# A change to a kernel

A Trainium2 kernel in Tile. Each change is traced through the code before it is run; then its result is given, and at the end why.

## The inputs

From the reference program:

~~~python
D_MODEL = 1024
BATCH = 1
SEQ = 512
DEPTH = 2
N_A = DEPTH // 2
N_B = DEPTH - N_A
N_HEADS = 16
HEAD_DIM = D_MODEL // N_HEADS
CONV_W = 31
FFN_DIM = 2816
FFN_CONV_W = 3
PLE_DIM = 256
Q_BLOCK = 128
LN_EPS = 1e-5
DN_ALPHA = (2.0 * DEPTH) ** 0.25
DN_BETA = (8.0 * DEPTH) ** -0.25
DEPTH_2 = 1
HEAD_DIM_2 = 64
ROPE_DIM = HEAD_DIM_2 // 4
ROPE_THETA = 500000.0
DIFF_HEADS = 4
DIFF_V_DIM = 2 * HEAD_DIM_2
NSA_HEADS = 8
NSA_KV_HEADS = 2
NSA_GROUP = NSA_HEADS // NSA_KV_HEADS
N_BRANCH = 3
CMP_BLOCK = 32
CMP_STRIDE = 16
CMP_HIDDEN = 4 * HEAD_DIM_2
SEL_BLOCK = 64
SEL_TOP_N = 16
WINDOW = 512
D_FF = 2816
SEL_Q_CHUNK = 64
MIX_WIDTH = DIFF_HEADS * DIFF_V_DIM + NSA_HEADS * HEAD_DIM_2
IN_SIZES = (DIFF_HEADS * 2 * HEAD_DIM_2, DIFF_HEADS * 2 * HEAD_DIM_2, DIFF_HEADS * DIFF_V_DIM,
            NSA_HEADS * HEAD_DIM_2) + (NSA_KV_HEADS * HEAD_DIM_2,) * 6 + (NSA_HEADS * N_BRANCH,)
IN_WIDTH = sum(IN_SIZES)
EPS = 1e-6
NEG_INF = -1e30
FORCE_SCORE = 1e9
def setup_inputs(seed=0):
    out = dict(first_inputs(seed))
    for name, value in second_inputs(seed + 1).items():
        if name != "x":
            out[name + "_2"] = value
    return out
def setup_inputs(seed=0):
    import zlib
    import numpy as np
    out = dict(_drawn_inputs(seed))
    spreads = {}
    factors = {'a_pw1_b': 4.302,
     'a_ln_g': 4.801,
     'a_ln_b': 4.452,
     'ffn_conv_b': 6.452,
     'lambda_k2_2': 40.875,
     'cmp_pe_k_2': 25.554,
     'a_pw2_b': 3.458}
    for name, (base, spread) in spreads.items():
        noise = np.random.default_rng([zlib.crc32(name.encode()), seed]).standard_normal(out[name].shape)
        drawn = base * np.exp(spread * noise) if base else spread * noise
        out[name] = jnp.asarray(drawn.astype(out[name].dtype))
    for name, factor in factors.items():
        out[name] = (out[name] * factor).astype(out[name].dtype)
    return out
~~~

## The kernel

This version passes the check below. Parts that the changes do not touch are left out, as marked.

~~~python
import math
from contextlib import ExitStack, contextmanager
import numpy as np
import concourse.bass as bass
import concourse.tile as tile
from concourse import mybir
from concourse.masks import make_identity
from concourse._compat import with_exitstack
F32 = mybir.dt.float32
F32R = mybir.dt.float32r
BF16 = mybir.dt.bfloat16
AF = mybir.ActivationFunctionType
OP = mybir.AluOpType
AX = mybir.AxisListType
P = 128
S = 512
D = 1024
F = 2816
ND = D // P
WCOLS = 4 * 264
NW = 4
# ... lines 22 to 29 stand in the diff
CPRIO = 50
KROWS = {"wv0": ((0, 4), (4, 8)), "wv1": ((0, 4), (4, 8)), "wvs": ((0, 3), (3, 6), (6, 8))}
SCALE = 0.125
ON_POOL = (0, 1, 2)
NF = F // P
CONV_W = 31
# ... lines 36 to 38 left out
A = (0, 256)
B = (256, 512)
# ... lines 41 to 43 left out
    at = 0
# ... lines 45 to 57 left out
def body(ctx: ExitStack, tc: tile.TileContext, ins, outs, stop=99):
# ... lines 59 to 61 left out
    wst = ctx.enter_context(tc.tile_pool(name="wst", bufs=3))
    wsp = ctx.enter_context(tc.tile_pool(name="wsp", bufs=NW))
    resp = ctx.enter_context(tc.tile_pool(name="res", bufs=1))
    tmp = ctx.enter_context(tc.tile_pool(name="tmp", bufs=2))
# ... lines 66 to 69 left out
    Pools.aux, Pools.mm = (ctx.enter_context(tc.tile_pool(name=f"ps_{t}", bufs=2, space=PSUM)) for t in ("aux", "mm"))
    @contextmanager
    def banks(**kinds):
        with ExitStack() as es:
            for t, n in kinds.items():
                setattr(Pools, t, es.enter_context(tc.tile_pool(name=f"ps_{t}", bufs=n, space=PSUM, reuse_waits="tile")))
# ... lines 76 to 85 left out
    def more_weights(n):
        with tc.tile_pool(name="wx", bufs=n, reuse_waits="tile") as Pools.more:
# ... lines 88 to 91 left out
    def dense():
        Pools.mturn = 0
        with banks(mx=4), tc.tile_pool(name="nrm", bufs=2, reuse_waits="tile") as Pools.nrm:
            yield
    def sbuf(name):
        return tc.tile_pool(name=name, bufs=1, reuse_waits="tile")
# ... lines 98 to 103 left out
    def wstage(src, nk=8, gain=None):
        w = wst.tile([P, WCOLS], F32, name="w", tag="w")
        n = nk * src.shape[-1]
        nc.sync.dma_start(w[:, :n].rearrange("p (k b) -> p k b", k=nk), src)
        if gain is not None:
            b = src.shape[-1]
            nc.gpsimd.tensor_mul(w[:, :n].rearrange("p (k b) -> p k b", k=nk), w[:, :n].rearrange("p (k b) -> p k b", k=nk),
                                 gain.unsqueeze(2).to_broadcast([P, nk, b]))
        return w[:, :n]
    def wsplit(w, nk=8, eng=None, place=None):
        n = w.shape[-1]
        if place:
            h, l = place
        else:
            pool = wsp if Pools.turn % (NW + Pools.extra) < NW else Pools.more
            Pools.turn += 1
            h = pool.tile([P, WCOLS], F32R, name="wh", tag="wh")
            l = pool.tile([P, WCOLS], F32R, name="wl", tag="wl")
        nc.scalar.activation(h[:, :n], w, AF.Copy)
        (eng or nc.vector).tensor_sub(l[:, :n], w, h[:, :n])
        return tuple(t[:, :n].rearrange("p (k b) -> p k b", k=nk) for t in (h, l))
    def wload(src, nk=8, eng=None):
        w = wstage(src, nk)
        with tc.high_priority(offset=WPRIO):
            return wsplit(w, nk, eng)
    def gemm(acc, w, xs, c=FULL, k0=0, start=True, stop=True):
# ... lines 130 to 140 left out
    def split(dst, src, c=FULL, eng=None):
# ... lines 142 to 174 left out
    class LayerNorm:
# ... lines 176 to 180 left out
        def add(self, m):
            y = self.ys[m][:, self.s]
            if self.n == 0:
                with tc.high_priority(offset=PRIO):
                    self.shift(y)
            nc.vector.tensor_sub(y, y, self.cs)
            self.more(m, y)
# ... lines 188 to 208 left out
        def finish(self):
# ... lines 210 to 213 left out
            mq = tmp.tile([P, 4], F32, name="mq", tag="mq")
# ... lines 215 to 226 left out
            self.bc = tmp.tile([P, 2, 256], F32, name="bc", tag="bc")
# ... lines 228 to 233 left out
    class RMSNorm:
# ... lines 235 to 238 left out
        def add(self, m):
            y = self.ys[m][:, self.s]
            if self.n == 0:
                nc.scalar.activation(self.s2, y, AF.Square)
            else:
                sq = Pools.nrm.tile([P, 256], F32, name="sq", tag="sq")
                nc.scalar.activation(sq, y, AF.Square)
                self.eng.tensor_add(self.s2, self.s2, sq)
            self.n += 1
# ... lines 248 to 254 left out
        st = tmp.tile([P, 4], F32, name="st", tag="st")
# ... lines 256 to 268 left out
    def rms_to_res(rn, g, after):
        bc = tmp.tile([P, 256], F32, name="rb", tag="bc")
# ... lines 271 to 278 left out
    class Rows:
        bc, by = None, None
# ... lines 281 to 290 left out
            Rows.bc = resp.tile([P, S], F32, name="rows", tag="rows")
# ... lines 292 to 299 left out
        with tc.high_priority(offset=LATE if rn.c is B else 0):
# ... lines 301 to 312 left out
        with tc.high_priority(offset=LATE2 if ln.c is B else 0):
            Rows.by[ln.c] = nx.finish(Rows.bc[:, ln.s])
    def tail(src, xs, evac, norm, after, nk=8, lag=8):
# ... lines 316 to 342 left out
    def conformer():
# ... lines 344 to 347 left out
        with more_weights(1), sbuf("conv") as cp, sbuf("convy") as yp_:
# ... lines 349 to 375 left out
            def conv_pe_parts(m):
# ... lines 377 to 387 left out
                for k0 in range(0, CONV_W, 4):
                    nk = min(4, CONV_W - k0)
                    ds.append([cp.tile([P, 4, P], F32R, name=t, tag=t, bufs=8) for t in ("dh", "dl")])
                    for dst, src in zip(ds[-1], (whr.bitcast(F32), wlo)):
                        nc.gpsimd.affine_select(
                            out=dst[:, :nk], in_=src[:, k0:k0 + nk].unsqueeze(2).to_broadcast([P, nk, P]),
                            pattern=[[0, nk], [-1, P]], compare_op=OP.is_equal, fill=0.0,
# ... lines 395 to 443 left out
    def conformer_out():
        def evac(m, ps, c):
            c = slice(*c)
            nc.vector.tensor_add(res[m][:, c], res[m][:, c], ps[:, c])
        tail(lambda m: ins["pw2"][m], xs, evac, lambda c: LayerNorm(res, c),
             lambda ln: ln_to_x(ln, "mix_g0", "mix_b0"))
    def ffn(i, after):
        with ExitStack() as es:
            fp = es.enter_context(sbuf("ffn"))
# ... lines 453 to 477 left out
            def up(f, c=FULL, st=None):
                st = {} if st is None else st
                if not st:
                    st["w"] = wload(ins["gate"][i, f]), wload(ins["up"][i, f])
                    st["last"] = fp.tile([P, 2], F32, name="last", tag="last", bufs=HEAD) if c is A else None
                    hs[f] = (fp.tile([P, S], F32R, name="hh", tag="hh", bufs=10),
                             fp.tile([P, S], F32R, name="hl", tag="hl", bufs=10))
# ... lines 485 to 500 left out
            def evac(m, ps, c):
                c = slice(*c)
                nc.vector.tensor_add(res[m][:, c], res[m][:, c], ps[:, c])
# ... lines 504 to 517 left out
    def sticks():
        with more_weights(2), sbuf("att") as ap:
# ... lines 520 to 553 left out
            def values(m, jjs=(0, 1), st=None):
                st = {} if st is None else st
                if not st:
                    st["w"] = [wload(ins["wv"][m // 2, h], 4) for h in range(2)]
                    vv[m] = vv[m + 1] = ap.tile([P, 4, 2, 256], F32R, name="vst", tag="vst", bufs=2)
                for jj in jjs:
                    pv = mmps("pv")
                    for j2 in range(2):
                        j = 2 * jj + j2
                        js = slice(j * P, (j + 1) * P)
                        o = pv[:, j2 * 256:(j2 + 1) * 256]
                        for k in range(ND):
                            wh, wl = (t[:, k % 4, :] for t in st["w"][k // 4])
                            xh, xl = xs[k]
                            nc.tensor.matmul(o, xh[:, js], wh, start=k == 0, stop=False)
                            nc.tensor.matmul(o, xh[:, js], wl, start=False, stop=False)
                            nc.tensor.matmul(o, xl[:, js], wh, start=False, stop=k == ND - 1)
                    src = pv.rearrange("p (j a b d) -> p j a b d", j=2, a=2, b=2)
                    dst = vv[m][:, 2 * jj:2 * jj + 2]
                    for b, h0, l0 in ((0, 0, 64), (1, 192, 128)):
                        hi, lo = dst[:, :, :, h0:h0 + 64], dst[:, :, :, l0:l0 + 64]
                        nc.scalar.activation(hi, src[:, :, :, b], AF.Copy)
                        nc.vector.tensor_sub(lo, src[:, :, :, b], hi)
                return st
# ... lines 578 to 581 left out
            def head(m, b):
                rows = slice(64 * b, 64 * b + 64)
                (qh, ql), (kh, kl) = ((h[rows], l[rows]) for h, l in qk[m])
                zs, Ls = [], {}
                for u, n in zip(UNITS, WIDTH):
                    z = bank("mm" if m >= ZM and UNITS.index(u) in ZN else "z", "z")
                    for j, at, q0 in u:
                        js = slice(j * P, (j + 1) * P)
# ... lines 590 to 606 left out
                pav = auxps("pav")
                nmm = 0
                for u, n, z in zip(UNITS, WIDTH, zs):
                    for j, at, q0 in u:
                        for j2 in range(3, j - 1, -1):
                            lh, ll, at2, q2 = Ls[j2]
# ... lines 613 to 637 left out
            for m in range(ND):
# ... lines 639 to 641 left out
                if m + 2 < ND:
                    project(m + 2)
                    if m % 2 == 0:
                        values(m + 2)
            for m in range(ND):
                x = tmp.tile([P, S], F32, name="x", tag="ct")
                nc.vector.tensor_add(x, xs[m][0], xs[m][1])
                split(xs[m], os_[m])
                nc.scalar.activation(res[m], x, AF.Copy, scale=ALPHA)
    def sticks_out(after):
        def evac(m, ps, c):
            c = slice(*c)
            nc.vector.tensor_add(res[m][:, c], res[m][:, c], ps[:, c])
# ... lines 655 to 662 stand in the diff
                s = slice(*c)
                if not st:
                    st["w"] = wload(ins[f"{n}_gate"][f]), wload(ins[f"{n}_up"][f])
                    hs[f] = (fp.tile([P, S], F32R, name="hh", tag="hh", bufs=9),
                             fp.tile([P, S], F32R, name="hl", tag="hl", bufs=9))
# ... lines 668 to 670 left out
                ct = tmp.tile([P, S], F32, name="ct", tag="ct")[:, :c[1] - c[0]]
# ... lines 672 to 682 left out
            for k0, k1 in ((0, 6), (6, 14)):
# ... lines 684 to 686 left out
                for m in range(ND):
                    po = mmps("po")
                    gemm(po, wload(ins[f"{n}_down"][m][:, k0:k1], k1 - k0), [hs[k] for k in range(k0, k1)])
                    if k0 == 0:
                        nc.scalar.activation(acc[m], po, AF.Copy)
                    else:
                        nc.vector.tensor_add(acc[m], acc[m], po)
            while f < NF:
                up(f)
                f += 1
            def evac(m, ps, c):
                c = slice(*c)
                nc.vector.tensor_add(acc[m][:, c], acc[m][:, c], ps[:, c])
# ... lines 700 to 716 stand in the diff
            nc.vector.tensor_copy(cmask, cmaskf)
            identb = lp.tile([P, P], BF16, name="identb")
            nc.vector.tensor_copy(identb, ident)
            negf = tmp.tile([P, P], F32, name="negf", tag="bc")
            nc.gpsimd.memset(negf, 0.0)
            nc.gpsimd.affine_select(out=negf, in_=negf, pattern=[[-1, P]], compare_op=OP.is_ge, fill=-1e30,
                                    base=0, channel_multiplier=1)
            negb = lp.tile([P, P], BF16, name="negb")
# ... lines 725 to 740 left out
            gates = mp.tile([P, 4, 24], F32, name="gates")
# ... lines 742 to 749 left out
            class Stream:
                waiting = []
                done = set()
                @staticmethod
                def later(gen, n=1):
                    Stream.waiting.append([n, gen])
                @staticmethod
                def tick(flush=False):
                    for item in list(Stream.waiting):
                        item[0] -= 1
                        if item[0] <= 0 or flush:
                            try:
# ... lines 762 to 785 stand in the diff
                specs.append((src, nk, gain, place))
# ... lines 787 to 795 stand in the diff
                n = c[1] - c[0]
                r = mp.tile([P, S], F32, name="r", tag="r", bufs=RB)[:, :n]
                u = swapped[rotate_steps.turn % SW][:, :n]
                rotate_steps.turn += 1
                nc.scalar.activation(r, ps[:, s], AF.Copy)
                for h in range(0, P, 64):
                    nc.scalar.dma_start(u[h:h + 8], r[h + 8:h + 16])
# ... lines 803 to 812 stand in the diff
                else:
                    nc.vector.scalar_tensor_tensor(dst[1][:, s], t, sc, dst[0][:, s], op0=OP.mult, op1=OP.subtract)
                Stream.done.add(name)
            rotate_steps.turn = 0
            def feat(b, dst, name=None, sc=1.0, cs=(A, B), kind="mm", evac=None):
                w = use(b)
                ps = bank(kind, "pf")
                for c in cs:
                    for k in (0, 4):
                        gemm(ps, w, xs[k:k + 4], c, k, start=k == 0, stop=k == 4)
                        yield 1.31
                c = (cs[0][0], cs[-1][1])
                Stream.later(evac(ps) if evac else rotate_steps(ps, dst, c, sc, name))
            def rows(bs, evac, js=range(4), g0=None, kind="mm", name=None):
                ws = [tuple(t[:, k] for t in w) for w in map(use, bs) for k in range(w[0].shape[1])]
                n = ws[0][0].shape[-1]
                def out(j, pv, last):
                    r = Rows.by[A if j < 2 else B][:, j % 2:j % 2 + 1]
                    if g0 is not None:
                        nc.scalar.activation(gates[:, j, g0:g0 + n - 256], pv[:, 256:n], AF.Copy, scale=r)
                    evac(j, pv, r)
                    if last:
                        Stream.done.add(name)
                    return
                    yield
                for j in js:
                    pv = bank(kind, "pv")
                    t = slice(j * P, (j + 1) * P)
                    o = pv[:, :n]
                    for k in range(ND):
                        wh, wl = ws[k]
                        xh, xl = xs[k]
                        nc.tensor.matmul(o, xh[:, t], wh, start=k == 0, stop=False)
                        nc.tensor.matmul(o, xh[:, t], wl, start=False, stop=False)
                        nc.tensor.matmul(o, xl[:, t], wh, start=False, stop=k == ND - 1)
                        if k % 4 == 3:
                            yield 1.31
                    Stream.later(out(j, pv, j == js[-1]))
# ... lines 851 to 857 left out
            class Softmax:
# ... lines 859 to 861 left out
                def unit(self, u, n):
# ... lines 863 to 868 left out
                    for i, at in u:
                        w = max((i + 1) * P, 256)
                        qs = slice(i * P, (i + 1) * P)
# ... lines 872 to 887 left out
                def units(self):
                    return [lambda u=u, n=n: self.unit(u, n) for u, n in zip(QUNITS, QWIDTH)]
# ... lines 890 to 893 left out
                def scale(self):
# ... lines 895 to 901 left out
            class Turned:
                turn = 0
# ... lines 904 to 907 left out
                def turn_unit(self, u, n):
                    zt = bank("zt", "zt")
# ... lines 910 to 918 left out
                    else:
                        ah, al = (lp2.tile([P, S], F32R, name=a, tag=a, bufs=AH) for a in ("ah", "al"))
                        w = slice(0, n)
                    nc.scalar.activation(ah[:, w], zt[:, w], AF.Copy)
                    nc.vector.tensor_sub(al[:, w], zt[:, w], ah[:, w])
                    self.out[u] = (ah, al)
                def times_values(self, u):
                    ah, al = self.out[u]
                    for j, at, q0 in u:
                        self.products(j, q0, ah[:, at:at + S - q0], al[:, at:at + S - q0])
                def steps(self):
# ... lines 930 to 939 stand in the diff
                def evac(j, pv, r):
# ... lines 941 to 960 stand in the diff
                    nc.gpsimd.memset(xp[:, :, 256:264], 0.0)
                    xr = tmp.tile([P, S], F32, name="xr", tag="ct")
                    nc.vector.tensor_mul(xr, ps, Rows.bc)
                    yield 1
                    for g in range(2):
                        src = xr[64 * g:64 * g + 64].rearrange("p (n two) -> p two n", two=2)
                        for par in range(2):
# ... lines 968 to 974 stand in the diff
                hls = {}
                def offset(k0):
                    st = tmp.tile([P, 4, 64], F32, name="st", tag="sg")
                    hl = lp2.tile([P, 4, 2, 64], F32R, name="sthl", tag="sthl", bufs=1)
                    for k in range(4):
                        nc.vector.tensor_scalar(st[:, k].rearrange("p (g c) -> p g c", g=2),
                                                xp[:, :, k0 + k:k0 + k + 249:8], pe[:, i, k0 + k:k0 + k + 1], None, op0=OP.add)
                    nc.scalar.activation(hl[:, :, 0], st, AF.Copy)
# ... lines 983 to 985 left out
                for k0 in range(0, 16, 4):
# ... lines 987 to 989 left out
                    for k in range(4):
                        lhs = hls[k0][:, k].rearrange("p a b -> p (a b)")
                        nc.tensor.matmul(ph[:, :256], lhs, wh[:, k], start=k0 + k == 0, stop=False)
                        nc.tensor.matmul(ph[:, :256], lhs, wl[:, k], start=False, stop=k0 + k == 15)
                    yield 0.87
                def rest():
                    hid = tmp.tile([P, 256], F32, name="hid", tag="ct")
                    nc.scalar.activation(hid, ph[:, :256], AF.Copy)
                    yield 1
                    pf = auxps("pf")
                    for f in range(2):
# ... lines 1001 to 1009 stand in the diff
                            nc.tensor.matmul(po[:, :64], w2[:, f], ge[:, f], start=f == 0, stop=f == 1)
# ... lines 1011 to 1017 stand in the diff
                                                 po[64 * g:64 * g + 64, 32 * g:32 * g + 32], AF.Copy)
                        nc.scalar.activation(kcd[0], kf, AF.Copy)
                        nc.vector.tensor_sub(kcd[1], kf, kcd[0])
                    else:
                        for g in range(2):
                            rw = slice(32 * g, 32 * g + 32)
                            h0 = 64 * g
                            nc.scalar.activation(vcd[rw, g, h0:h0 + 64], po[rw, :64], AF.Copy)
                            nc.vector.tensor_sub(vcd[rw, g, 64 - h0:128 - h0], po[rw, :64], vcd[rw, g, h0:h0 + 64])
# ... lines 1027 to 1029 left out
            def compressed(q, t, out):
# ... lines 1031 to 1047 left out
                nc.vector.tensor_mul(sc, sc, cmask[:, 1].unsqueeze(2).to_broadcast([P, 4, 2, 32]))
                sm = tmp.tile([P, 8], F32, name="csm", tag="csm")
                nc.vector.tensor_reduce(sm, flat, axis=AX.X, op=OP.add)
                nc.vector.tensor_scalar_max(sm, sm, 0.5)
                nc.vector.reciprocal(sm, sm)
                nc.vector.tensor_mul(sm.rearrange("p (i g) -> p i g", g=2), sm.rearrange("p (i g) -> p i g", g=2),
                                     gates[:, :, t:t + 5:4])
                nc.vector.tensor_mul(flat, flat, sm.unsqueeze(2).to_broadcast([P, 8, 32]))
                yield 1
# ... lines 1057 to 1067 stand in the diff
                    r1 = p1.factors()
                    nc.vector.tensor_scalar_mul(r1, r1, nlam)
                    p1.scale()
                    for u, a, b in zip(QUNITS, p0.parts, p1.parts):
                        for i, at in u:
                            s = slice(at, at + (i + 1) * P)
                            nc.vector.scalar_tensor_tensor(a[:, s], a[:, s], r0[:, i:i + 1], b[:, s],
# ... lines 1075 to 1081 stand in the diff
                        for w, a in ((vh, ah), (vh, al), (vl, ah)):
                            nc.tensor.matmul(pav[:, q0:], w[:, j, hs], a, start=n[0] == 0, stop=n[0] == 11,
                                             skip_group_check=True)
                            n[0] += 1
                    def norm():
                        o = os_[h]
                        nc.scalar.activation(o, pav, AF.Copy)
                        sq = tmp.tile([P, S], F32, name="osq", tag="ct")
                        nc.scalar.activation(sq, o, AF.Square)
                        yield 1
                        rs = rms_sums(sq, 4, 0)
                        yield 2
                        bc = tmp.tile([P, S], F32, name="obc", tag="bc")
                        rms_spread(rs, 4, bc)
                        yield 1
                        nc.vector.tensor_mul(o, o, bc)
# ... lines 1098 to 1106 stand in the diff
                    p.scale()
# ... lines 1108 to 1118 stand in the diff
                        if br == 1:
                            return
                        while not st["pc"]:
                            Stream.tick()
                        nc.tensor.matmul(pav, vcd[:, g], st["pc"][0], start=False, stop=True, skip_group_check=True)
                        def out():
                            rw, orow = slice(64 * g, 64 * g + 64), slice(64 - 64 * g, 128 - 64 * g)
                            other = tmp.tile([P, S], F32, name="other", tag="bc")
                            nc.scalar.activation(other[rw], pav[orow], AF.Copy)
                            nc.vector.tensor_add(os_[4 + t][rw], pav[rw], other[rw])
                            Stream.done.add(f"n{t}{g}")
                            return
# ... lines 1131 to 1252 stand in the diff
                x = tmp.tile([P, S], F32, name="x", tag="ct")
                (nc.vector if m == 7 else nc.gpsimd).tensor_add(x, xs[m][0], xs[m][1])
                split(xs[m], os_[m], eng=nc.vector if m > 5 else nc.gpsimd)
                nc.scalar.activation(res[m], x, AF.Copy)
    def mixer_out(after):
        with sbuf("mixo") as mp:
            acc = [mp.tile([P, S], F32, name=f"acc{m}", tag=f"acc{m}") for m in range(ND)]
            def evac(m, ps, c):
                c = slice(*c)
                nc.scalar.activation(acc[m][:, c], ps[:, c], AF.Copy)
# ... lines 1263 to 1288 left out
    with banks(zt=2, z=2):
# ... lines 1290 to 1310 left out
def layout(a):
# ... lines 1312 to 1318 left out
    for _, src, how in VECS:
# ... lines 1320 to 1332 left out
    for name, src in (("gate", "ffn_w_gate"), ("up", "ffn_w_up"), ("down", "ffn_w_down"),
                      ("pleg", "ple_w_gate"), ("plep", "ple_w_proj")):
        o[name] = np.stack([blocks(a[src][i]) for i in range(2)])
    o["wq"], o["wk"], o["wo"] = blocks(a["b_wq"][0]), blocks(a["kv_wk"]), blocks(a["b_wo"][0])
    o["wv"] = np.ascontiguousarray(
        a["kv_wv"].reshape(2, 4, P, 4, 256).transpose(3, 0, 2, 1, 4))
    for n, src in (("f1", "ff1"), ("f2", "ff2")):
        for t in ("gate", "up", "down"):
            o[f"{n}_{t}"] = blocks(a[f"{src}_w_{t}_2"][0])
    w = a["w_in_2"][0]
    dq, dk, dv, nq, kc, vc, ks, vs, kw, vw, gl = np.split(
        w, np.cumsum([512, 512, 512, 512, 128, 128, 128, 128, 128, 128]), axis=1)
    nq = nq.reshape(D, 2, 4, 64).transpose(0, 2, 1, 3).reshape(D, 512)
# ... lines 1346 to 1352 stand in the diff
    wo = a["w_out_2"][0]
    o["wout"] = blocks(np.concatenate(
        [wo[:512], wo[512:].reshape(2, 4, 64, D).transpose(1, 0, 2, 3).reshape(512, D)], axis=0))
    o["lam"] = np.ascontiguousarray(np.concatenate(
        [a[f"lambda_{n}_2"] for n in ("q1", "q2", "k1", "k2")], axis=0).T)
    o["pe"] = np.ascontiguousarray(np.stack(
        [a[f"cmp_pe_{n}_2"][0].reshape(16, P).T for n in "kv"], axis=1))
    o["cw1"] = np.ascontiguousarray(np.stack(
# ... lines 1361 to 1366 left out
    rope = np.zeros((P, 2, S), np.float32)
# ... lines 1368 to 1378 left out
def kernel(**inputs):
# ... lines 1380 to 1383 left out
    ins = {
# ... lines 1385 to 1393 left out
~~~

## The check

Each version is built for the chip and then run in the instruction-level simulator with its race detector on. The run must end, and the outputs must be finite and agree with the reference within bounds. A version can fail by a data race, a semaphore race, a deadlock, NaN or inf, wrong values, a read of memory that it has not written, or a refusal by the build. The simulator fills memory that was never written with NaN and refuses most reads of bytes that still belong to an earlier tile. Tile gives a tile its slot at its first write; tiles of one tag take their slots in the order in which the code first writes them, while other ready work may be reordered; a deadlock over slots is found when the kernel is built.

## Change 1, to the kernel above

~~~diff
--- before.py
+++ after.py
@@ -22,8 +22,14 @@
 HEAD = 4
 PRIO = 600
 LK, AH, PB, RB, SW = 1, 3, 3, 2, 2
-LOAD_AHEAD, SPLIT_AHEAD, SPARE = 3, 2, True
-US = (14.0, 8.0, 8.0, 4.0, 4.0, 4.0, 4.0, 2.0)
+LOAD_AHEAD, SPLIT_AHEAD = 3, 2
+GPRIO, APRIO = 400, 0
+FIRST, Y1, Y2 = 6, 3, 2
+US = 4.4
+GELU = -2 * math.sqrt(2 / math.pi)
+PATTERNS = {4: "zzfuufzuufuzfufu", 7: "zzfuufzuufzufzufuzfz", 0: "uufufuufuu"}
+ORDER = ("n00", "n01", "n10", "n11", "t0", "n20", "n21", "t1", "n30", "t2", "n31", "t3")
+REST = ("t0", "v0", "q0 free", "q2", "t0 free", "t1", "q1 free", "q3", "t1 free", "t2", "v0 free", "v1", "t2 free", "t3")
 WPRIO = 400
 ZM, ZN, QB = 7, (1,), 3
 LATE, LATE2 = 0, 0
@@ -655,8 +661,8 @@
         tail(lambda m: ins["wo"][m], xs, evac, lambda c: LayerNorm(res, c), after)
     def swiglu(n, after):
         with ExitStack() as es:
-            fp = es.enter_context(sbuf("swi"))
-            acc = [fp.tile([P, S], F32, name=f"acc{m}", tag=f"acc{m}") for m in range(ND)]
+            ap, fp = (es.enter_context(sbuf(t)) for t in ("acc", "swi"))
+            acc = [ap.tile([P, S], F32, name=f"acc{m}", tag=f"acc{m}") for m in range(ND)]
             hs = {}
             def up(f, c=FULL, st=None):
                 st = {} if st is None else st
@@ -700,17 +706,20 @@
             tail(lambda m: ins[f"{n}_down"][m][:, 14:22], [hs[k] for k in range(14, 22)], evac,
                  lambda c: RMSNorm(acc, c), after)
     def mixer():
-        with sbuf("mixa") as lp, sbuf("mixb") as mp, sbuf("mixc") as lp2, sbuf("mixd") as vp:
+        with sbuf("mixa") as lp, sbuf("mixb") as mp, sbuf("mixq") as mq, sbuf("mixc") as lp2, sbuf("mixd") as vp:
             last_keys = [tuple(lp.tile([P, S], F32R, name=f"z{t}{i}", tag=f"z{t}{i}") for t in "hl") for i in range(LK)]
             os_ = res
             mgain = vec[:, VEC["mpre"]:VEC["mpre"] + ND]
             rope = mp.tile([P, 2, S], F32, name="rope")
             nc.sync.dma_start(rope, ins["rope"])
-            for s in (slice(*A), slice(*B)):
-                nc.vector.tensor_mul(rope[:, :, s], rope[:, :, s], Rows.bc[:, s].unsqueeze(1).to_broadcast([P, 2, 256]))
             swapped = [mp.tile([P, S], F32, name=f"sw{i}", tag=f"sw{i}") for i in range(SW)]
-            for t in swapped:
-                nc.gpsimd.memset(t, 0.0)
+            with tc.high_priority(offset=GPRIO):
+                for t in swapped:
+                    nc.gpsimd.memset(t, 0.0)
+            for c in (A, B):
+                with tc.high_priority(offset=GPRIO if c is A else 0):
+                    s = slice(*c)
+                    nc.vector.tensor_mul(rope[:, :, s], rope[:, :, s], Rows.bc[:, s].unsqueeze(1).to_broadcast([P, 2, 256]))
             cmaskf = tmp.tile([P, 2, 4, 32], F32, name="cmaskf", tag="sg")
             nc.sync.dma_start(cmaskf, ins["cmask"])
             cmask = lp.tile([P, 2, 4, 32], BF16, name="cmask")
@@ -762,24 +771,32 @@
                                 item[0] = next(item[1])
                             except StopIteration:
                                 Stream.waiting.remove(item)
+            def step():
+                if fill.wait and fill.wait not in Stream.done:
+                    return False
+                fill.wait = None
+                x = next(fill.gen, None)
+                if x is None:
+                    return False
+                if isinstance(x, str):
+                    fill.wait = x
+                    return step()
+                fill.debt -= x
+                return True
             def fill(us):
                 fill.debt += us
                 Stream.tick()
-                while fill.debt > 0:
-                    try:
-                        fill.debt -= next(fill.gen)
-                    except StopIteration:
-                        fill.debt = 0
-                        break
+                while fill.debt > 0 and step():
                     Stream.tick()
-            fill.debt = 0.0
+                fill.debt = min(fill.debt, 2.0)
+            fill.debt, fill.wait = 0.0, None
             def need(*names):
+                n = 0
                 while not all(n in Stream.done for n in names):
-                    try:
-                        fill.debt -= next(fill.gen)
-                        Stream.tick()
-                    except StopIteration:
-                        Stream.tick(True)
+                    step()
+                    Stream.tick()
+                    n += 1
+                    assert n < 1000, names
             specs = []
             loaded, ready = [], []
             def plan(src, nk=8, gain=None, place=None):
@@ -787,9 +804,11 @@
                 return len(specs) - 1
             def use(i):
                 for n in range(len(loaded), min(i + 1 + LOAD_AHEAD, len(specs))):
-                    loaded.append(wstage(*specs[n][:3]))
+                    with tc.high_priority(offset=GPRIO if n < FIRST else 0):
+                        loaded.append(wstage(*specs[n][:3]))
                 for n in range(len(ready), min(i + 1 + SPLIT_AHEAD, len(specs))):
-                    ready.append(wsplit(loaded[n], specs[n][1], place=specs[n][3]))
+                    with tc.high_priority(offset=WPRIO if n < FIRST else 0):
+                        ready.append(wsplit(loaded[n], specs[n][1], place=specs[n][3]))
                 return ready[i]
             def rotate_steps(ps, dst, c, sc, name=None):
                 s = slice(*c)
@@ -803,10 +822,10 @@
                     nc.scalar.dma_start(u[h + 8:h + 16], r[h:h + 8])
                 t = tmp.tile([P, S], F32, name="t", tag="ct")[:, :n]
                 nc.vector.tensor_mul(t, ps[:, s], rope[:, 0, s])
-                yield 2
+                yield Y1
                 nc.gpsimd.tensor_mul(u, u, rope[:, 1, s])
                 nc.gpsimd.tensor_add(t, t, u)
-                yield 1
+                yield Y2
                 nc.scalar.activation(dst[0][:, s], t, AF.Copy, scale=sc)
                 if sc == 1.0:
                     nc.vector.tensor_sub(dst[1][:, s], t, dst[0][:, s])
@@ -930,10 +949,10 @@
                     t = [lambda u=u, n=n: self.turn_unit(u, n) for u, n in zip(UNITS, KWIDTH)]
                     m = [lambda u=u: self.times_values(u) for u in UNITS]
                     return t, m
-            def pair(h, l, bufs):
-                return tuple(mp.tile([P, S], F32R, name=n, tag=n, bufs=bufs) for n in (h, l))
-            def values(of):
-                return tuple(vp.tile([P, 4 * 256], F32R, name=n + of, tag=n + of)[:, :].rearrange("p (j d) -> p j d", j=4)
+            def pair(h, l, bufs, pool=mp):
+                return tuple(pool.tile([P, S], F32R, name=n, tag=n, bufs=bufs) for n in (h, l))
+            def values():
+                return tuple(vp.tile([P, 4 * 256], F32R, name=n, tag=n).rearrange("p (j d) -> p j d", j=4)
                              for n in ("vh", "vl"))
             def diff_value(vd):
                 vh, vl = vd
@@ -941,20 +960,19 @@
                     nc.scalar.activation(vh[:, j], pv[:, :256], AF.Copy, scale=r)
                     nc.vector.scalar_tensor_tensor(vl[:, j], pv[:, :256], r, vh[:, j], op0=OP.mult, op1=OP.subtract)
                 return evac
-            def nsa_value(vn):
-                vs = [t.rearrange("p j (g d) -> p j g d", g=2) for t in vn]
-                def evac(j, pv, r):
-                    for b, t in enumerate(vs):
-                        for g, h0 in ((0, 0), (1, 64)):
-                            src = pv[:, b * P + g * 64:b * P + g * 64 + 64]
-                            hi, lo = t[:, j, g, h0:h0 + 64], t[:, j, g, 64 - h0:128 - h0]
-                            nc.scalar.activation(hi, src, AF.Copy, scale=r)
-                            nc.vector.scalar_tensor_tensor(lo, src, r, hi, op0=OP.mult, op1=OP.subtract)
-                    if j == 3:
-                        nc.scalar.activation(gates, gates, AF.Sigmoid)
-                return vs, evac
+            def nsa_value(j, pv, r):
+                src = pv[:, :256].rearrange("p (b g d) -> p b g d", b=2, g=2)
+                hi, lo = vn[:, j, :, 0:4:3], vn[:, j, :, 1:3]
+                nc.scalar.activation(hi, src, AF.Copy, scale=r)
+                for b in range(2):
+                    nc.vector.scalar_tensor_tensor(lo[:, b], src[:, b], r, hi[:, b], op0=OP.mult, op1=OP.subtract)
+                if j == 3:
+                    nc.vector.tensor_scalar(gates, gates, -1.0, 80.0, op0=OP.mult, op1=OP.min)
+                    nc.scalar.activation(gates, gates, AF.Exp)
+                    nc.vector.tensor_scalar(gates, gates, 1.0, None, op0=OP.add)
+                    nc.vector.reciprocal(gates, gates)
             def compress(i, b, bw):
-                w2 = tmp.tile([P, 2, P], F32, name="w2", tag="w2", bufs=1)
+                w2 = lp.tile([P, 2, P], F32, name="w2", tag="w2")
                 nc.sync.dma_start(w2, ins["cw2"][i])
                 xp = lp2.tile([P, 528], F32, name="xp", tag="xp").rearrange("p (g n) -> p g n", g=2)
                 def evac(ps):
@@ -968,7 +986,6 @@
                             nc.scalar.activation(xp[64 * par:64 * par + 64, g, :256], src[:, par], AF.Copy)
                     Stream.done.add(f"x{i}")
                 yield from feat(b, None, evac=evac)
-                yield from compress.between[i]()
                 while f"x{i}" not in Stream.done:
                     Stream.tick()
                 ph = mmps("ph")
@@ -1001,9 +1018,20 @@
                         for h in range(2):
                             nc.tensor.matmul(pf[:, f * 64:f * 64 + 64], hid[:, f * P:(f + 1) * P],
                                              ident[:, h * 64:h * 64 + 64], start=h == 0, stop=h == 1)
-                    ge = tmp.tile([P, 2, 64], F32, name="ge", tag="ge", bufs=1)
-                    nc.scalar.activation(ge, pf[:, :P].rearrange("p (f c) -> p f c", f=2), AF.Gelu_apprx_tanh)
-                    yield 2
+                    ge, gx = (tmp.tile([P, P], F32, name=n, tag=n, bufs=1) for n in ("ge", "gx"))
+                    nc.scalar.activation(gx, pf[:, :P], AF.Square)
+                    nc.vector.tensor_scalar(gx, gx, 0.044715 * GELU, GELU, op0=OP.mult, op1=OP.add)
+                    nc.scalar.activation(ge, pf[:, :P], AF.Copy)
+                    yield 1
+                    nc.vector.tensor_mul(gx, gx, ge)
+                    nc.vector.tensor_scalar(gx, gx, 80.0, None, op0=OP.min)
+                    nc.scalar.activation(gx, gx, AF.Exp)
+                    yield 1
+                    nc.vector.tensor_scalar(gx, gx, 1.0, None, op0=OP.add)
+                    nc.vector.reciprocal(gx, gx)
+                    nc.vector.tensor_mul(ge, ge, gx)
+                    ge = ge.rearrange("p (f c) -> p f c", f=2)
+                    yield 1
                     po = auxps("po")
                     for f in range(2):
                         if i == 0:
@@ -1011,7 +1039,7 @@
                         else:
                             nc.tensor.matmul(po[:64, :64], ge[:, f], w2[:, f, :64], start=f == 0, stop=f == 1)
                     if i == 0:
-                        kf = tmp.tile([P, 64], F32, name="kf", tag="ge", bufs=1)
+                        kf = tmp.tile([P, 64], F32, name="kf", tag="gx", bufs=1)
                         nc.gpsimd.memset(kf, 0.0)
                         for g in range(2):
                             nc.scalar.activation(kf[64 * g:64 * g + 64, 32 * g:32 * g + 32],
@@ -1057,11 +1085,12 @@
                 zt = bank("zt", "zt")
                 for i in range(4):
                     nc.tensor.transpose(zt[:64, i * P:(i + 1) * P], sc[:, i].rearrange("p a b -> p (a b)"), ident)
-                pc = lp2.tile([P, S], F32R, name="pc", tag="pc", bufs=2)
+                pc = lp.tile([P, S], F32R, name="pc", tag="pc")
                 nc.scalar.activation(pc[:64], zt[:64], AF.Copy)
                 nc.vector.tensor_sub(pc[64:], zt[:64], pc[:64])
                 out.append(pc)
-            def diff_job(h, st):
+            def diff_job(h):
+                st = tiles[h]
                 p0, p1 = (Softmax(st["q"], st["k"], slice(64 * i, 64 * i + 64)) for i in range(2))
                 def combine():
                     r0 = p0.factors()
@@ -1075,7 +1104,7 @@
                                                            op0=OP.mult, op1=OP.add)
                 def use_():
                     hs = slice(h % 2 * P, (h % 2 + 1) * P)
-                    vh, vl = st["v"]
+                    vh, vl = vd[h // 2]
                     pav = auxps("pav")
                     n = [0]
                     def products(j, q0, ah, al):
@@ -1098,9 +1127,9 @@
                         nc.vector.tensor_scalar_mul(o, o, sub8)
                         Stream.done.add(f"o{h}")
                     return Turned(p0, products), lambda: Stream.later(norm())
-                return p0.units() + p1.units() + [combine], use_
+                return p0.units() + p1.units() + [combine], (use_, f"v{h // 2}", f"v{h // 2} free" if h % 2 else None)
             def nsa_job(t, g, br, st):
-                p = Softmax(st["q"], st["k"][br], slice(64 * g, 64 * g + 64))
+                p = Softmax(qs[t], (None, ks, kw)[br], slice(64 * g, 64 * g + 64))
                 def scale():
                     r = p.factors()
                     nc.vector.tensor_mul(r, r, gates[:, :, 8 * br + t + 4 * g])
@@ -1108,11 +1137,11 @@
                 def use_():
                     if br == 1:
                         st["pav"] = auxps("pav")
-                    pav, vt = st["pav"], st["v"][br]
+                    pav = st["pav"]
                     n = [0]
                     def products(j, q0, ah, al):
                         for a in (ah, al):
-                            nc.tensor.matmul(pav[:, q0:], vt[:, j, g], a, start=br == 1 and n[0] == 0, stop=False,
+                            nc.tensor.matmul(pav[:, q0:], vn[:, j, br - 1, 2 * g:2 * g + 2], a, start=br == 1 and n[0] == 0, stop=False,
                                              skip_group_check=True)
                             n[0] += 1
                     def end():
@@ -1131,122 +1160,98 @@
                             yield
                         Stream.later(out())
                     return Turned(p, products), end
-                return p.units() + [scale], use_
-            def weave(job, prev, us):
-                make, use_ = job if job else ([], None)
+                return p.units() + [scale], (use_, "vs256", None)
+            def weave(job, prev, us, mark=None):
+                make, use_ = job
+                using, after = [], None
                 if prev:
-                    t, end = prev()
+                    need(prev[1])
+                    t, end = prev[0]()
                     turn, times = t.steps()
-                    using = [turn[0], turn[1], times[0], turn[2], times[1], times[2], end]
-                else:
-                    using = []
-                n = max(len(make), len(using), 1)
-                im = iu = 0
-                for i in range(n):
-                    while im < len(make) * (i + 1) // n:
-                        make[im]()
-                        im += 1
-                    fill(us / n)
-                    while iu < len(using) * (i + 1) // n:
-                        using[iu]()
-                        iu += 1
+                    using, after = [turn[0], turn[1], times[0], turn[2], times[1], times[2], end], prev[2]
+                pattern = PATTERNS[len(make)]
+                for c in pattern:
+                    if c == "f":
+                        fill(us / pattern.count("f"))
+                    elif c == "z":
+                        make.pop(0)()
+                        if len(make) == 1:
+                            Stream.done.add(mark)
+                    elif using:
+                        using.pop(0)()
+                        if not using:
+                            Stream.done.add(after)
+                assert not make and not using
                 return use_
             win = ins["win"]
-            dq, dk, dv = pair("dqh", "dql", 1), pair("dkh", "dkl", 1), values("d")
-            vn = values("n")
-            ks, kw = pair("ksh", "ksl", 1), pair("kwh", "kwl", 1)
-            spare = [None, None]
-            if SPARE:
-                spare = [tuple(vp.tile([P, 2 * S + 256], F32R, name="p", tag="p", bufs=PB) for _ in range(2)),
-                         tuple(vp.tile([P, 4 * 256], F32R, name=n + "n", tag=n + "n") for n in ("vh", "vl"))]
-            def plan_rows(name):
-                return [plan(ins[f"{name}{h}"], k1 - k0, mgain[:, k0:k1]) for h, (k0, k1) in enumerate(KROWS[name])]
-            bq, bk = plan(win[0], gain=mgain), plan(win[4], gain=mgain)
-            bv = plan_rows("wv0")
-            bks, bkw = (plan(win[14 + i], gain=mgain, place=spare[i]) for i in range(2))
+            vn = vp.tile([P, 4, 2, 4, 64], F32R, name="vn")
+            ks, kw = pair("ksh", "ksl", 1, mq), pair("kwh", "kwl", 1, mq)
+            spare = [tuple(vp.tile([P, 2 * S + 256], F32R, name="p", tag="p", bufs=PB) for _ in range(2)),
+                     tuple(vp.tile([P, 4 * 256], F32R, name=n, tag=n) for n in ("vh", "vl"))]
+            def plan_rows(name, places=(None,) * 3):
+                return [plan(ins[f"{name}{h}"], k1 - k0, mgain[:, k0:k1], p)
+                        for (h, (k0, k1)), p in zip(enumerate(KROWS[name]), places)]
+            qs = {0: pair("qh", "ql", 2, mq)}
+            bqs, bks, bkw = {0: plan(win[8], gain=mgain)}, plan(win[14], gain=mgain), plan(win[15], gain=mgain)
+            bvs = plan_rows("wvs", [None] + spare)
             def firsts(c, js):
-                yield from feat(bq, dq, "t0q" + str(c[0]), SCALE, (c,), "zt")
-                yield from feat(bk, dk, "t0k" + str(c[0]), 1.0, (c,), "zt")
-                yield from rows(bv, diff_value(dv), js, 0, "z", "v0" + str(c[0]))
-                yield from feat(bks, ks, "ks" + str(c[0]), 1.0, (c,))
+                yield from feat(bqs[0], qs[0], "q0" + str(c[0]), SCALE, (c,), "zt")
+                yield from feat(bks, ks, "ks" + str(c[0]), 1.0, (c,), "zt")
                 yield from feat(bkw, kw, "kw" + str(c[0]), 1.0, (c,))
+                yield from rows(bvs, nsa_value, js, 0, "z", "vs" + str(c[0]))
             run(firsts(A, (0, 1)))
-            bvs = plan_rows("wvs")
-            bq0 = plan(win[8], gain=mgain)
-            bkc = plan(win[12], gain=mgain)
-            cw = [None, None]
-            cw[0] = [plan(ins["cw1"][0, n], 4) for n in range(4)]
-            bvc = plan(win[13], gain=mgain)
-            cw[1] = [plan(ins["cw1"][1, n], 4) for n in range(4)]
-            bt, bqn = {}, {0: bq0}
-            for t in range(1, 4):
-                bt[t] = plan(win[t], gain=mgain), plan(win[4 + t], gain=mgain)
-                bqn[t] = plan(win[8 + t], gain=mgain)
-                if t == 1:
-                    bv1 = plan_rows("wv1")
-            vs, nsa_evac = nsa_value(vn)
-            qs, dv1 = {}, [None]
-            tiles = {}
-            def nothing():
-                return
-                yield
-            compress.between = {0: nothing, 1: nothing}
+            bc, cw = {}, {}
+            for i in range(2):
+                bc[i] = plan(win[12 + i], gain=mgain)
+                cw[i] = [plan(ins["cw1"][i, n], 4) for n in range(4)]
+            bqs[1] = plan(win[9], gain=mgain)
+            bt, bv = {}, {}
+            for n in REST:
+                if n[0] == "q":
+                    bqs[int(n[1])] = plan(win[8 + int(n[1])], gain=mgain)
+                elif n[0] == "t":
+                    bt[int(n[1])] = [plan(win[i + int(n[1])], gain=mgain) for i in (0, 4)]
+                elif n[0] == "v":
+                    bv[int(n[1])] = plan_rows(f"wv{n[1]}")
+            vd, tiles = {}, {}
             def query(t):
-                qs[t] = pair("qh", "ql", 2)
-                yield from feat(bqn[t], qs[t], f"q{t}", SCALE)
+                qs[t] = pair("qh", "ql", 2, mq)
+                yield from feat(bqs[t], qs[t], f"q{t}", SCALE)
             def diff_qk(h):
                 tiles[h] = {"q": pair("dqh", "dql", 1), "k": pair("dkh", "dkl", 1)}
                 yield from feat(bt[h][0], tiles[h]["q"], f"t{h}q", SCALE)
                 yield from feat(bt[h][1], tiles[h]["k"], f"t{h}k")
+            def diff_v(i):
+                vd[i] = values()
+                yield from rows(bv[i], diff_value(vd[i]), name=f"v{i}")
             def products():
                 yield from firsts(B, (2, 3))
-                yield from rows(bvs, nsa_evac, g0=8, name="vs")
-                yield from query(0)
-                yield from compress(0, bkc, cw[0][0])
-                yield from compress(1, bvc, cw[1][0])
-                yield from diff_qk(1)
+                for i in range(2):
+                    yield from compress(i, bc[i], cw[i][0])
                 yield from query(1)
-                dv1[0] = values("d")
-                yield from rows(bv1, diff_value(dv1[0]), name="v1")
-                for t in (2, 3):
-                    yield from diff_qk(t)
-                    yield from query(t)
+                for n in REST:
+                    if len(n) > 2:
+                        yield n
+                    else:
+                        yield from {"q": query, "t": diff_qk, "v": diff_v}[n[0]](int(n[1]))
             fill.gen = products()
-            need("t0q256", "t0k256")
-            tiles[0] = {"q": dq, "k": dk}
-            prev = None
-            def add(job, us, *names):
-                nonlocal prev
-                need(*names)
-                prev = weave(job, prev, us)
-            def diff(h, us):
-                need(*((f"t{h}q", f"t{h}k") if h else ("t0q256", "t0k256")))
-                if h < 2:
-                    need("v0256")
-                    tiles[h]["v"] = dv
+            prev, pcs = None, {}
+            for n in ORDER:
+                if n[0] == "t":
+                    h = int(n[1])
+                    need(f"t{h}q", f"t{h}k")
+                    prev = weave(diff_job(h), prev, 2 * US, f"t{h} free")
                 else:
-                    need("v1")
-                    tiles[h]["v"] = dv1[0]
-                add(diff_job(h, tiles[h]), us)
-            def nsa(t, us):
-                need(f"q{t}", "ks256", "kw256", "vs")
-                pc = []
-                for g in range(2):
-                    st = {"q": qs[t], "k": {1: ks, 2: kw}, "v": {1: vs[0], 2: vs[1]}, "pc": pc}
-                    add(nsa_job(t, g, 1, st), us)
+                    t, g = int(n[1]), int(n[2])
+                    need(*((f"q{t}",) if t else ("q00", "q0256")), "ks0", "ks256")
+                    st = {"pc": pcs.setdefault(t, [])}
+                    prev = weave(nsa_job(t, g, 1, st), prev, US)
                     if g == 0:
                         need("c0", "c1")
-                        Stream.later(compressed(qs[t], t, pc))
-                    add(nsa_job(t, g, 2, st), us)
-            diff(0, US[0])
-            nsa(0, US[1])
-            diff(1, US[2])
-            nsa(1, US[3])
-            diff(2, US[4])
-            nsa(2, US[5])
-            diff(3, US[6])
-            nsa(3, US[7])
-            add(None, 0.0)
+                        Stream.later(compressed(qs[t], t, st["pc"]))
+                    need("kw0", "kw256")
+                    prev = weave(nsa_job(t, g, 2, st), prev, US, f"q{t} free" if g else None)
+            weave(([], None), prev, 0.0)
             while Stream.waiting:
                 Stream.tick()
             for m in range(ND):
@@ -1346,7 +1351,7 @@
     o["win"] = blocks(np.concatenate([dq, dk, nq, kc, vc, ks, kw], axis=1))
     gl = gl.reshape(D, 8, 3)
     gl = gl.transpose(0, 2, 1).reshape(D, 24)
-    for name, x in (("wv0", (dv[:, :256], gl[:, :8])), ("wv1", (dv[:, 256:],)), ("wvs", (vs, vw, gl[:, 8:]))):
+    for name, x in (("wv0", (dv[:, :256],)), ("wv1", (dv[:, 256:],)), ("wvs", (vs, vw, gl))):
         x = np.concatenate(x, axis=1).reshape(ND, P, -1).transpose(1, 0, 2)
         for h, (k0, k1) in enumerate(KROWS[name]):
             o[f"{name}{h}"] = np.ascontiguousarray(x[:, k0:k1])
~~~

### Trace

1. The hunks in order.
 - Constants: `SPARE` goes; `GPRIO`, `FIRST = 6`, `PATTERNS`, `ORDER` and `REST` come.
 - `swiglu`: `acc` moves to its own pool.
 - `mixer` head: new pool `mixq`; the `sw` memsets and rope scaling are reordered under priorities.
 - `step`/`fill`/`need`: the generator may yield a string, which makes it wait for that name in `Stream.done`.
 - `use`: priorities for n < 6.
 - `rotate_steps`: delays Y1 and Y2.
 - `values`, `nsa_value`: one tile `vn` [P,4,2,4,64]; sigmoid written through Exp.
 - `compress`: `w2` moves to `lp`; gelu through Exp with tags `ge` and `gx`; `between` removed.
 - `compressed`: `pc` moves to `lp` with one buffer.
 - Jobs, `weave`: patterns and "free" marks.
 - Planning: `firsts` now does q0, ks, kw, wvs; `bc`, `cw` and `bqs[1]` follow, and what is left is planned from `REST`.
 - `layout`: all 24 gate columns move into `wvs`.

2. Does `vn` keep the old layout? `hi = vn[:, j, :, 0:4:3]` is [P,2,2,64] over (b, g), with g=0 in block 0 and g=1 in block 3; `lo` takes blocks 1 and 2. The matmul reads `2 * g:2 * g + 2`: g=0 gets (hi, lo), g=1 gets (lo, hi). The old code had hi at h0=0 for g=0 and at h0=64 for g=1 inside a 128-column group. These are the same. Gates: n = 256+24 = 280, and `gates[:, j, 0:24]` is filled by `pv[:, 256:280]`. Closed.

3. Do the patterns count out? Key 4: z at positions 1, 2, 7, 12 gives 4; u gives 7; f gives 5. Key 7: z 7, u 7. Key 0: u 7, f 3. `using` has 3 turns, 3 products and `end`, so 7. The `make` lists are 3+1 and 3+3+1 if `QUNITS` has three entries, a line left out. Closed as far as it is printed.

4. Gelu: GELU = -2·sqrt(2/pi), so gx = x·GELU·(1+0.044715x²), and x/(1+exp(gx)) is the tanh form. `min 80` keeps exp near 5.5e34, finite. For the gates, min(-x, 80), then exp, +1 and reciprocal is the sigmoid. `kf` takes tag `gx` after the last read of `gx`. Closed.

5. `pc` with one buffer: `compressed` for t=1 is queued after the weave of n10 branch 1, which has already emitted the `end` of n01 branch 2, the last reader of pc for t=0. For t=2 the reader n11 ends in the weave of t0; for t=3 the reader n21 ends in the weave of t1. Closed.

6. Do the waits in `REST` close on each other? "q0 free" is marked in n01 branch 2, before q2 is needed at n20. "t0 free" is marked in t0, before t1. "q1 free" in n11. "v0 free" when t1's products end in n30, before `v1` is needed in n31. "t2 free" in t2. The name waits are sound.

7. Which plan indices come out? Before `run(firsts(A, ...))`: bqs[0]=0, bks=1, bkw=2, bvs=3, 4, 5, with 4 and 5 placed in `spare`. So 0, 1, 2 and 3 take the four slots of tag `wh` and of `wl` in `wsp` (NW=4). Then bc0=6, cw0=7-10, bc1=11, cw1=12-15, bqs[1]=16. Widths: 3·280=840 in 1056 or 1280, and 2·280=560 in 1024. They fit.

8. The loop over `REST`:
 `if n[0] == "q": bqs[int(n[1])] = plan(win[8 + int(n[1])], gain=mgain)`.
 It has no test for the " free" strings; only `products()` has `if len(n) > 2`. By hand: "t0" gives bt[0]=[17,18]; "v0" gives 19, 20; "q0 free" starts with q and its n[1] is "0", so bqs[0] = 21. "q2" is 22; "t0 free" rebinds bt[0]=[23,24]; "t1" is 25, 26; "q1 free" rebinds bqs[1]=27; "v0 free" rebinds bv[0] in the same way. The last trip, "t3", gives 39, 40.

9. Does the rebinding reach a use? `firsts` reads `feat(bqs[0], qs[0], ...)` when the generator runs. The A pass used 0. The B pass runs through `fill.gen`, after the loop, so it calls `use(21)`. The weights are the same block win[8], so the values would agree; the question is slots.

10. `use(21)`: `for n in range(len(loaded), min(i + 1 + LOAD_AHEAD, len(specs)))` stages 6 to 24, and the second loop splits 6 to 23 at once, 18 pairs with `place` None. None of these has been read when q0 B's gemm on 21 is emitted. Only afterwards come ks B (weight 1), kw B (weight 2), the wvs rows (weight 3), then compress (6 to 15).

11. Can the scheduler work around it by reordering? Tile 6 takes weight 0's slot, whose readers were all in pass A. Tile 7 needs slot 1, 2 or 3.
 - Weight 1 is read by ks B, whose bank is kind "zt", the same tag as q0 B. Banks of one tag are first written in code order, and q0 B's gemm waits for weight 21. Weight 1 stays held.
 - Weight 2 is read by kw B in "mm" and weight 3 by rows in "z"; these may run ahead and give slots to 7 and 8.
 - Weight 6 is read by compress's `feat` in the other "mm" bank; that gives a slot to 9.
 - Held now: 1, 7, 8, 9. Tile 10 needs one of them.

12. Can 7, 8 or 9 be released? Their reader is compress's `ph`, in a bank of `mm` (two bufs per the pool line). kw B's bank is emptied by `r`, tag `r`, RB=2, whose tiles are first written after q0 B's `r`, and that copy waits for q0 B's gemm. compress's own bank is emptied into `xr`, tag `ct`, which follows q0 B's `t` of the same tag. Neither bank empties, so `ph` cannot start. Also, its operands `hls` come from `xp`, which comes from `xr`. So 7, 8 and 9 stay held.

13. The cycle: q0 B's gemm waits for weight 21; weight 21 waits in tag order behind 10; 10 waits for a slot held by 1, 7, 8 or 9; their readers wait for q0 B through `zt`, `r` and `ct`. What if `Pools.extra` (a left-out line) adds slots here? `more_weights` is opened with 1 or 2 where printed, far fewer than the 15 unread pairs from 7 to 21. Weights 16 to 20 have no readers now, but they stand behind 10. The cycle remains.

14. Remaining places. SBUF: `vn`+`vh`+`vl` is 8+8 KiB, equal to the old four value tiles; `pc` loses 2 KiB and `gx` adds 512 bytes. No space problem. `p` with three buffers: the spare pair plus n00's first; the second softmax follows `need("c0", "c1")`, after the rows have read spare. Closed.

15. Weighing: value layout, gates, gelu, patterns and the free marks hold. The only fault is the planning loop treating "q0 free" as a plan for q0, which makes pass B split 18 weights ahead of the readers of the four slots. It does not depend on timing and is met when Tile assigns slots, in the build. The forecast is a deadlock over the `wh`/`wl` slots.

Verdict before the run: it deadlocks (chance of passing: 4 in 100).

### Result

The version deadlocked.

~~~text
DeadlockException: Deadlock detected!
Tile xp_16983 (needed by I-17060, InstMemset from kernel.py::979) is waiting for a slot of tag 'xp' (without tag= or offset=, a tile's tag is its name) of pool 'mixc' (bufs=1); all of that tag's slots are held by xp_16851.
Tile w2_16981 (needed by I-16982, InstDMACopy from kernel.py::976) is waiting for a slot of tag 'w2' (without tag= or offset=, a tile's tag is its name) of pool 'mixa' (bufs=1); all of that tag's slots are held by w2_16849.
Tile wh_16585 (needed by I-16587, InstActivation from kernel.py::128) is waiting for a slot of tag 'wh' (without tag= or offset=, a tile's tag is its name) of pool 'wsp' (bufs=4); all of that tag's slots are held by wh_16335, wh_16573, wh_16577, wh_16581.
Tile w_16536 (needed by I-16537, InstDMACopy from kernel.py::113) is waiting for a slot of tag 'w' (without tag= or offset=, a tile's tag is its name) of pool 'wst' (bufs=3); all of that tag's slots are held by w_16529, w_16531, w_16534.
If the tiles on a line above must be live at the same time, raise bufs= for their tag or give some of them another tag.
  line 1394, in kernel: with tile.TileContext(nc, schedule_with_timeline_sim=True) as tc:
~~~

## Trying a fix

Steps 8 to 13 found it: `wh_16585` is weight 10; `wh_16335` is weight 1, the other three 7 to 9. `REST` planning must skip the free marks. Separately, n00's `scale()` reads `gates` before row 3 is emitted, so its `need` gains "vs256".

~~~diff
--- before.py
+++ after.py
@@ -1208,4 +1208,6 @@
             bt, bv = {}, {}
             for n in REST:
+                if len(n) > 2:
+                    continue
                 if n[0] == "q":
                     bqs[int(n[1])] = plan(win[8 + int(n[1])], gain=mgain)
@@ -1244,5 +1246,5 @@
                 else:
                     t, g = int(n[1]), int(n[2])
-                    need(*((f"q{t}",) if t else ("q00", "q0256")), "ks0", "ks256")
+                    need(*((f"q{t}",) if t else ("q00", "q0256")), "ks0", "ks256", "vs256")
                     st = {"pc": pcs.setdefault(t, [])}
                     prev = weave(nsa_job(t, g, 1, st), prev, US)
~~~

Indices now follow use order, 0 to 30: pass B reuses weight 0, and each later split takes a slot whose readers are already emitted. Without "vs256", `need` stops just before `out(3)` is queued, and debt near -13 keeps `fill` idle, leaving gates row 3 unwritten. The added wait starts compress one step sooner, a small risk. Left-out slot uses and numerical bounds remain the larger doubt. Chance of passing: 72 in 100.

The patched version passed the check.

The run confirms that both edits together clear the deadlock and the check; neither was tested alone, and the patched version was not run on a chip. The patch cures the planning fault and orders `gates` before `scale`. The "vs256" wait gives up little: n00's units now follow row 3's `out` and the first compress step in code order; row 3's matmuls stood before them already. The same wait inside `scale()` would keep the units ahead of both in code order.

## Why change 1 failed

The rule, from the check's description: tiles of one tag take slots in code order. A look-ahead that splits past the slots deadlocks when the readers that would free them depend, through data or tag order, on a split that waits behind; a later reader that is free of that split may still run ahead, as those of weights 2, 3 and 6 did in step 11. Before the change no list mixed markers with plans, and plan order was the order of first use.

The second fault's rule: a read emitted before the write cannot wait for it. The old `nsa` named "vs" in `need`. The patched version keeps `bqs[0]` at plan 0: a cure.

On a chip. The build stops while the instructions are being ordered, so no program exists and nothing reaches a chip.

The trace in hindsight. Steps 8 to 13 decided it: the rebinding to 21, the 18 splits and the held slots. Their tag-order argument stands.

Step 15 is false in "The only fault is the planning loop". `need` for n00 ends at the tenth generator step, when `ks256` is done. Row j=3's `out` is queued only at step 11. `fill.debt` is then about -13, so the three fills before `scale` only tick. `scale` reads `gates[:, :, 8 * br + t + 4 * g]` before column j=3 and the sigmoid are emitted. This is recounted from the code; no run had the planning guard without the "vs256" wait. Step 15's "gates ... hold" falls with it.

Steps 3, 13 and 14 rested partly on left-out lines: `QUNITS`, `Pools.extra` and the Softmax body.

To carry over. When a list gains marker strings, check every loop over it for the filter, then recount how many tiles one look-ahead call allocates before their readers are emitted. For a tile filled by a generator, count its steps up to the first read, since `need` waits only for the names it is given.
